# A change to a kernel

A Trainium2 kernel in raw Bass. Each change is traced through the code before it is run; then its result is given, and at the end why.

## The inputs

From the reference program:

~~~python
D_MODEL = 2048
BATCH = 1
SEQ = 256
DEPTH = 1
HEAD_DIM = 64
N_MIX_HEADS = D_MODEL // HEAD_DIM
A_HEADS = 3 * N_MIX_HEADS // 8
B_GROUPS = N_MIX_HEADS // 4
C_HEADS = N_MIX_HEADS - A_HEADS - B_GROUPS
A_WIDTH = A_HEADS * HEAD_DIM
B_WIDTH = B_GROUPS * HEAD_DIM
C_WIDTH = C_HEADS * HEAD_DIM
D_MIX = A_WIDTH + B_WIDTH + C_WIDTH
DILATED_PATTERNS = ((128, 1), (512, 4), (2048, 16))
BLOCK = 128
REL_BUCKETS = 32
REL_MAX_DISTANCE = 2048
CHUNK = 128
W_LORA = 64
A_LORA = 64
G_LORA = 256
C_LORA = W_LORA + A_LORA + G_LORA
C_IN_COLS = 3 * C_WIDTH + C_LORA
RWKV_GN_EPS = 64e-5
MEM_TOKENS = 256
MEM_HEADS = 4
MEM_HEAD_DIM = 128
MEM_INNER = MEM_HEADS * MEM_HEAD_DIM
D_FF = 5632
CONV_WIDTH = 3
IN_COLS = 3 * A_WIDTH + 2 * B_WIDTH + C_IN_COLS
NORM_EPS = 1e-6
NEG_INF = -1e30
DEPTH_2 = 2
GRID_W = 64
CTX_LEN = 256
D_MIX_2 = D_MODEL
D_CONV = D_MIX_2 // 4
D_ATTN = D_MIX_2 // 2
D_POOL = D_MIX_2 // 4
N_HEADS = 8
V_DIM = D_ATTN // N_HEADS
QK_DIM = V_DIM // 2
def setup_inputs(seed=0):
    out = dict(first_inputs(seed))
    for name, value in second_inputs(seed + 1).items():
        if name != "x":
            out[name + "_2"] = value
    return out
def setup_inputs(seed=0):
    import zlib
    import numpy as np
    out = dict(_drawn_inputs(seed))
    spreads = {}
    factors = {'rwkv_a0': 2.91,
     'rwkv_k_k': 38.327,
     'rwkv_ln_bias': 8.0,
     'ffn_conv_b': 6.769,
     'ctx_2': 4.477,
     'c_ctx_2': 2.921,
     'lam_q1_2': 8.0,
     'lam_k1_2': 8.0,
     'lam_q2_2': 64.0,
     'lam_k2_2': 64.0,
     'subln_g_2': 57.28,
     'pool_scale_2': 46.123}
    for name, (base, spread) in spreads.items():
        noise = np.random.default_rng([zlib.crc32(name.encode()), seed]).standard_normal(out[name].shape)
        drawn = base * np.exp(spread * noise) if base else spread * noise
        out[name] = jnp.asarray(drawn.astype(out[name].dtype))
    for name, factor in factors.items():
        out[name] = (out[name] * factor).astype(out[name].dtype)
    return out
~~~

## The kernel

This version passes the check below. Parts that the changes do not touch are left out, as marked.

~~~python
import math
from contextlib import ExitStack
import numpy as np
import concourse.bass as bass
from concourse import mybir
F32 = mybir.dt.float32
F32R = mybir.dt.float32r
ACT = mybir.ActivationFunctionType
ALU = mybir.AluOpType
AX = mybir.AxisListType
P = 128
T = 256
D = 2048
KC = D // P
HEAD = 64
A_TILES, B_TILES, C_TILES = 6, 4, 6
A_HEADS = 12
FF = 5632
FT = FF // P
MEM_HEADS = 4
SLOTS = 4
SLOT = KC * P
DOWN = FT // 4
RMS1_EPS, GN_EPS, RMS2_EPS, LN2_EPS = 1e-6, 64e-5, 1e-5, 1e-5
ALPHA = (2 * 2) ** 0.25
# ... lines 26 to 28 left out
TURN = [piece for m in range(4) for piece in [("mod", 4 * m + k) for k in range(4)] + [("in1", m)]]
# ... lines 30 to 49 stand in the diff
def conv_tile(n):
# ... lines 51 to 55 left out
GATE_TILES = [("a", h) for h in range(8)]
# ... lines 57 to 62 stand in the diff
for _layer in range(2):
    FREED.append([])
    for _j, (_kind, _) in enumerate(BESIDE[_layer]):
# ... lines 66 to 78 left out
for _name, _n in VECS:
# ... lines 80 to 101 left out
    scaled = np.log(np.maximum(dd, 1) / 16) / np.log(2048 / 16)
# ... lines 103 to 124 left out
        lo, hi = np.clip(tok - w // 2, 0, T), np.clip(tok + w - w // 2, 0, T)
# ... lines 126 to 129 left out
def build(nc, d):
    with ExitStack() as ctx:
        def sem(name):
            return ctx.enter_context(nc.semaphore(name))
# ... lines 134 to 137 left out
        class Memory:
            def __init__(self, stack, suffix, dtype):
                self.parts, start = [], 0
                for name, n in AREAS:
                    self.parts.append((start, start + n, stack.enter_context(nc.sbuf_tensor(name + suffix, [P, n], dtype))))
# ... lines 143 to 152 left out
        bk = [ctx.enter_context(nc.psum_tensor(f"bank{i}", [P, 512], F32)) for i in range(8)]
# ... lines 154 to 164 left out
        X_AT = whole.at
# ... lines 166 to 169 left out
        X, H, Y = ([tiles(a[:, s * KC * T:(s + 1) * KC * T]) for s in range(2)] for a in (x_all, h_all, y_all))
        H2 = h_all.rearrange("p (s t n) -> p t s n", s=2, n=T)
        X2 = x_all.rearrange("p (s t n) -> p t s n", s=2, n=T)
        Y2 = y_all.rearrange("p (s t n) -> p t s n", s=2, n=T)
        Z = tiles(z_all)
        HI_AT = whole.at
        whole.take(2 * SLOT)
        w_hi = [arena_r[:, HI_AT + i * SLOT:HI_AT + (i + 1) * SLOT] for i in range(2)]
        w_lo = [arena_r[:, i * SLOT:(i + 1) * SLOT] for i in range(SLOTS)]
        class Split:
            def __init__(self, full, hi, lo):
                def view(mem, start, streams):
                    a = mem[:, start:start + streams * KC * T]
                    return a.rearrange("p (s t n) -> p t s n", s=streams, n=T)
                (f_at, n), (h_at, _), (l_at, _) = full, hi, lo
                self.full, self.hi, self.lo = view(arena, f_at, n), view(arena_r, h_at, n), view(arena_r, l_at, n)
                self.hi_f = self.hi.bitcast(F32)
        kbase = whole.take(2 * P + 8)
        ident, ones, mod_sel = kbase[:, 0:P], kbase[:, P:2 * P], kbase[:, 2 * P:2 * P + 8]
        vecs = whole.take(NV)
        def vec(name):
            o, n = VOFF[name]
            return vecs[:, o:o + n]
        MOD = whole.take(96 * 2).rearrange("p (t s) -> p t s", s=2)
        lam = whole.take(16)
        stat = whole.take(512)
# ... lines 196 to 199 left out
        gemm_done, gemm_free = sem("gemm_done"), sem("gemm_free")
        sq_ready, sum_ready, var_ready, std_ready = (
            sem(n) for n in ("sq_ready", "sum_ready", "var_ready", "std_ready"))
        w_high, w_split, rhs_made, rhs_high, rhs_split = (
            sem(n) for n in ("w_high", "w_split", "rhs_made", "rhs_high", "rhs_split"))
# ... lines 205 to 207 left out
        def S(name):
            if name not in named:
                named[name] = sem(name)
            return named[name]
# ... lines 212 to 234 left out
        def at(view, i):
# ... lines 236 to 238 left out
        X0_AT, X1_AT, H0_AT, H1_AT, Y0_AT, Y1_AT = (X_AT + i * KC * T for i in range(6))
        Z28_AT = Z_AT + 28 * T
# ... lines 241 to 247 stand in the diff
        RHS["out21"].hi_f = RHS["out21"].hi.bitcast(F32)
        a1 = Area(H1_AT, KC * T)
# ... lines 250 to 255 left out
        g_line = h1.take(384)
# ... lines 257 to 299 left out
        ACT_FIRST = (0, 16, 32, FT)
# ... lines 301 to 306 left out
        Z5 = tiles(z_all, 512)
# ... lines 308 to 334 left out
        def _(sp):
            sp.dma_start(kbase, d["k_base"]).then_inc(S("base_loaded"), 16)
            for q in range(4):
                c = slice(q * KC * T // 4, (q + 1) * KC * T // 4)
# ... lines 339 to 345 stand in the diff
                    k = s - SLAB0[name]
                    if 0 <= k < ns:
# ... lines 348 to 353 left out
            def in_turn(kind, n, i):
                src, k = (d["w_in"], i * 4 + (23 + n)) if kind == "in1" else (d["w_mod"], i * 16 + n)
# ... lines 356 to 361 stand in the diff
                sp.dma_start(slot[k % SLOTS], d["w_in"][k, :, :]).then_inc(w_in_slot[k % SLOTS], 16)
            for kind, n in TURN:
                if kind == "in1":
                    sp.wait_ge(gemm_done, 23 + n)
# ... lines 366 to 370 left out
            with sp.Fori(0, 5) as i:
                for kind, n in TURN:
                    if kind == "in1":
                        sp.wait_ge(gemm_done, i * 4 + (23 + 4 + n))
                    else:
                        sp.wait_ge(S("mod_read"), i * 16 + (16 + n - SLOTS + 1))
                    in_turn(kind, n, i + 1)
# ... lines 378 to 384 stand in the diff
                                 src[at, :, :].rearrange("a p n -> p (a n)") if not isinstance(at, int) else src[at, :, :]
                                 ).then_inc(w_in_slot[(s0 + k) % SLOTS], 16)
# ... lines 387 to 392 left out
                full = (ns - SLOTS) // SLOTS
                if full >= 2:
                    with sp.Fori(0, full) as i:
                        for j in range(SLOTS):
                            done, count, per_turn = used(s0 + j)
                            sp.wait_ge(done, i * per_turn + count)
                            load(j, bass.ds(i * SLOTS + (SLOTS + off + j), 1))
                else:
                    full = 0
# ... lines 402 to 408 stand in the diff
        @block.gpsimd
# ... lines 410 to 415 stand in the diff
            load(sgu_w, d["sgu_w"], "sgu_loaded")
# ... lines 417 to 423 stand in the diff
            pool.wait_ge(S("line_stored"), 16)
            pool.wait_ge(gemm_done, TILE0["in1"] + 23)
# ... lines 426 to 455 left out
        def _(pe):
# ... lines 457 to 474 left out
            def colsum4(buf, width, bank):
                if all_sums[0]:
                    pe.wait_ge(S("sum_read"), all_sums[0] - (bank == 6))
                all_sums[0] += 1
                sums[0] += 4
                for k in range(KC):
                    if k % 4 == 0:
                        pe.wait_ge(sq_ready, sums[0] - 3 + k // 4)
                    part_sum(buf, width, bank, k)
                finish_sum(width, bank)
# ... lines 485 to 493 left out
            def part_sum(buf, width, bank, k):
                m = k % 4
# ... lines 496 to 505 stand in the diff
                def tile(j, i):
                    s = s0 + j
                    pe.wait_ge(w_in_slot[s % SLOTS], (i + (s // SLOTS + 1)) * 16)
# ... lines 509 to 550 left out
            def begin(name):
                rhs = RHS[name]
                order = [4 * q + m for q in OUT_ORDER for m in range(4)]
                for part in (order[0:3 * KC // 4], order[3 * KC // 4:]):
                    for j in range(2):
# ... lines 556 to 559 left out
                        for k in part:
# ... lines 561 to 563 left out
                            for m, (w, x) in enumerate(((w_hi[p % 2], rhs.hi), (w_hi[p % 2], rhs.lo), (w_lo[s % SLOTS], rhs.hi))):
                                last = mm(bk[t % 2][:, 0:rhs.hi.shape[2] * T], w[:, c], x[:, k],
# ... lines 566 to 579 stand in the diff
                    if kind == "in1":
                        bank = bk[(23 + n) % 2]
# ... lines 582 to 890 left out
                tiles_summed("out1", group, out1_sq)
            finish_sum(T, 7)
            memory = memory_tiles("kvb")
# ... lines 894 to 1025 left out
            def turned2(layer, t):
# ... lines 1027 to 1034 left out
                else:
# ... lines 1036 to 1038 left out
                        pe.wait_ge(S("v_token"), 8 * layer + t - 17)
# ... lines 1040 to 1045 stand in the diff
                    for comp in range(2):
                        rows = slice(64 * comp, 64 * comp + 64)
# ... lines 1048 to 1095 left out
            for layer in range(2):
                name = f"in2{layer}"
                for t in range(24):
                    if layer == 0:
# ... lines 1100 to 1103 left out
                        else:
                            if t == 12:
# ... lines 1106 to 1136 stand in the diff
                act.wait_ge(w_in_slot[s % SLOTS], (i * turn + (s // SLOTS + 1)) * 16)
                for half in (slice(0, n // 2), slice(n // 2, n)):
                    act.copy(w_hi[p % 2][:, half], slot[s % SLOTS][:, half]).then_inc(w_high, 1)
            def rhs_highs(name, quarters=range(4)):
                r = RHS[name]
                for q in quarters:
                    if name == "out20":
                        act.wait_ge(rhs_made, RHS0[name] + 1)
                    elif name == "out21" and q == OUT_ORDER[3]:
                        act.wait_ge(S("gated"), 16)
                    elif name != "out21":
                        act.wait_ge(rhs_made, RHS0[name] + (OUT1_ORDER.index(q) if name == "out1" else q) + 1)
                    act.copy(r.hi[:, 4 * q:4 * q + 4], r.full[:, 4 * q:4 * q + 4]).then_inc(rhs_high, 1)
# ... lines 1150 to 1181 left out
            def squares_of_x(add_norms):
                for q in range(4):
# ... lines 1184 to 1188 left out
                    f(H[0][:, c], X[0][:, c], ACT.Square).then_inc(sq_ready, 1)
            squares_of_x(0)
            root()
# ... lines 1192 to 1198 stand in the diff
                f(lora[0][0:64, :], Z[0:64, 44, :], ACT.Tanh)
# ... lines 1200 to 1202 left out
            evac("in1", lambda t: at(Z, t + 3) if isinstance(t, int) and t >= 21 else at(Z, t + 26), n=23,
                 between={22: lora_inputs})
# ... lines 1205 to 1459 left out
            for layer in range(2):
                name, w = f"in2{layer}", 512 // (layer + 1)
                ns = 2 - layer
                def z_to(o, width):
                    return lambda t: at(Z5[:, :, 0:width], t + o)
# ... lines 1465 to 1473 left out
                def beside2(j):
# ... lines 1475 to 1497 left out
                    if j == 30:
                        act.wait_ge(S("beside_dve"), 8 * (layer + 1))
# ... lines 1500 to 1507 stand in the diff
                    act.wait_ge(S("down_used"), 3 * 16)
# ... lines 1509 to 1511 left out
                    for q in range(4):
                        c = slice(4 * q, 4 * q + 4)
                        act.wait_ge(x_ready, 8 + q + 1)
                        for k in range(4 * q, 4 * q + 4):
                            last = f(H[0][:, k, :], X[0][:, k, :], ACT.Identity, scale=MOD[:, 16 + k, 0:1], bias=MOD[:, k, 0:1])
                        last.then_inc(rhs_made, 1)
# ... lines 1518 to 1530 stand in the diff
                        act.copy(RHS["in20_late"].hi[:, k:k + 2], RHS["in20"].hi[:, k:k + 2]).then_inc(S("hi_moved"), 1)
# ... lines 1532 to 1536 left out
                for step, (n, sd, h, keys, own) in enumerate(todo):
# ... lines 1538 to 1558 left out
                    f(own.t1, own.t1, ACT.Sqrt).then_inc(S("d_std"), 1)
                    for m in range(layer, PER[layer] - 1):
                        beside2(j + m)
# ... lines 1562 to 1573 stand in the diff
            step = Chain(dve, dve_step)
            counts = {"sum": 0, "std": 0}
            def stt(out, in0, scalar, in1, op0=ALU.mult, op1=ALU.mult):
                return v.scalar_tensor_tensor(out, in0, scalar, in1, op0, op1)
            def tt(out, in0, in1, op=ALU.mult):
                return v.tensor_tensor(out, in0, in1, op)
            def ts(out, in0, s1, s2=None, op0=ALU.mult, op1=ALU.add):
                if s2 is None:
                    return v.tensor_scalar(out, in0, s1, None, op0)
                return v.tensor_scalar(out, in0, s1, s2, op0, op1)
            def wait_sum():
# ... lines 1585 to 1603 stand in the diff
            def normed(dst, src, gain, n):
# ... lines 1605 to 1611 left out
            def low(name, t, i=0, halves=(0, 1)):
                s, p = SLAB0[name] + t, SPLIT0[name] + t
                n, turn = (DOWN * P, 16) if name == "down" else (SLOT, 8)
                for m in halves:
                    half = slice(m * n // 2, (m + 1) * n // 2)
                    dve.wait_ge(w_high, i * turn + (2 * p + m + 1))
                    last = tt(w_lo[s % SLOTS][:, half], slot[s % SLOTS][:, half], w_hi[p % 2].bitcast(F32)[:, half], ALU.subtract)
                if m:
                    last.then_inc(w_split, 1)
            def lows(name, first, n):
                turns(dve, n, lambda j, i: low(name, first + j, i))
            def rhs_low(name, q):
                r, c = RHS[name], slice(4 * q, 4 * q + 4)
                order = OUT_ORDER if name in ("out20", "out21") else OUT1_ORDER if name == "out1" else range(4)
                dve.wait_ge(rhs_high, RHS0[name] + order.index(q) + 1)
                tt(r.lo[:, c], r.full[:, c], r.hi_f[:, c], ALU.subtract).then_inc(rhs_split, 1)
            def rhs_made_and_split(name, make):
                for q in range(4):
                    make(q).then_inc(rhs_made, 1)
                    if q:
                        rhs_low(name, q - 1)
                rhs_low(name, 3)
            def norm_quarter(dst, src, gain):
                return lambda q: normed(dst[:, 4 * q:4 * q + 4], src[:, 4 * q:4 * q + 4], gain[:, 4 * q:4 * q + 4], 4)
            def gains(n):
# ... lines 1637 to 1650 stand in the diff
                init = 0.8 - 0.6 * math.exp(-0.3 * layer)
                step(ts(lam[:, 10 + layer:11 + layer], lam[:, 8 + layer:9 + layer], -1.0, -init))
# ... lines 1653 to 1687 left out
                    dve.sem_inc(S("sum_read"), 1)
# ... lines 1689 to 1731 left out
                    dve.sem_inc(S("sum_read"), 1)
                    step(v.reciprocal(stat[:, 0:T], stat[:, 0:T]))
                    normed(Z[:, 22:26], Z[:, 22:26], vec("gsn"), B_TILES).then_inc(S("g_normed"), 1)
                def gated(half):
                    dve.wait_ge(S("mixed"), half + 1)
                    for c in (2 * half, 2 * half + 1):
                        y = Y[0][:, 6 + c, :]
                        m = bk[6][:, (c % 2) * T:(c % 2 + 1) * T].rearrange("p (t n) -> p t n", n=P)
                        step(tt(y.rearrange("p (t n) -> p t n", n=P), m, spread(sgu_b[:, c, :], 2), ALU.add))
                        last = tt(y, y, Z[:, 18 + c, :])
                    last.then_inc(S("b_gated"), 1)
# ... lines 1743 to 1837 left out
                dve.sem_inc(S("sum_read"), 1)
# ... lines 1839 to 1953 left out
            def modulate(layer, s, quarter=None):
                m = MOD[:, layer * 48:layer * 48 + 48, s]
                for k in range(KC) if quarter is None else range(4 * quarter, 4 * quarter + 4):
                    last = ts(H[s][:, k, :], X[s][:, k, :], m[:, 16 + k:17 + k], m[:, k:k + 1])
                return last
            step(modulate(0, 1))
            dve.sem_inc(S("ctx_modulated"), 1)
# ... lines 1961 to 1966 stand in the diff
                out = f"out2{layer}"
                conv2 = vec("conv2")[:, 12 * layer:12 * layer + 12].rearrange("p (k c) -> p c k", c=4)
                def rope(t):
                    if t == 0:
                        dve.wait_ge(S("rope_loaded"), 16 * (layer + 1))
                    dve.wait_ge(S("rot"), 16 * layer + t + 1)
                    dve.wait_ge(S("roped"), 16 * layer + t) if 16 * layer + t else None
                    z = Z5[:, t, 0:T]
                    tt(rope_t1, z, rope_cos)
                    step(tt(rope_t2, bk[2 + t % 2][:, 0:T], rope_sin))
                    tt(z, rope_t1, rope_t2, ALU.add).then_inc(S("roped"), 1)
# ... lines 1978 to 2019 left out
                if layer == 0:
                    r = RHS[name]
                    for q in range(4):
# ... lines 2023 to 2027 left out
# ... lines 2028 to 2038 stand in the diff
# ... lines 2039 to 2099 left out
                dve.sem_inc(y_ready, 1)
                if layer == 0:
# ... lines 2102 to 2153 stand in the diff
# ... lines 2154 to 2166 left out
    lam = lambda x, y: np.concatenate([np.concatenate([a[x], a[y]]).T, zeros((64, 4), f)])
# ... lines 2168 to 2183 left out
    up = tiled(a["ffn_w_up"][0], KC)[order]
    down = tiled(a["ffn_w_down"][0], FT)
# ... lines 2186 to 2196 left out
        "w_in2": np.concatenate([tiled(w, KC)[o] for w, o in zip(a["w_in_2"], in2_order())]),
        "w_out2": np.concatenate([tiled(w, KC) for w in a["w_out_2"]]),
# ... lines 2199 to 2217 left out
~~~

## The check

Each version is built for the chip and then run in the instruction-level simulator with its race detector on. The run must end, and the outputs must be finite and agree with the reference within bounds. A version can fail by a data race, a semaphore race, a deadlock, NaN or inf, wrong values, a read of memory that it has not written, or a refusal by the build. The simulator fills memory that was never written with NaN and refuses most reads of bytes that still belong to an earlier tile.

## Change 1, to the kernel above

~~~diff
--- before.py
+++ after.py
@@ -30,20 +30,22 @@
 IN1_US, MOD_US = 0.434, 0.87
 BESIDE_TILES, BESIDE_SLABS = 23 + 6 * 4, 23 + 6 * 16
 STAGES = [("in1", BESIDE_TILES, BESIDE_SLABS), ("kva", 4, 4), ("out1", 16, 16), ("kvb", 4, 4), ("q", 4, 4), ("wo", 16, 4),
-          ("up", 88, 88), ("down", 16, 64), ("in20", 56, 56), ("out20", 16, 16), ("in21", 56, 56), ("out21", 16, 16)]
+          ("up", 88, 88), ("down", 16, 64), ("in20", 56, 56),
+          ("out20", 8, 8), ("out20_x", 8, 8), ("out20_ctx", 8, 8), ("in21", 56, 56), ("out21", 16, 16)]
 TILE0, SLAB0 = {}, {}
 _t = _s = 0
 for _name, _nt, _ns in STAGES:
     TILE0[_name], SLAB0[_name] = _t, _s
     _t, _s = _t + _nt, _s + _ns
 TILES = {name: nt for name, nt, _ in STAGES}
-SPLIT = [("in1", 0, 23), ("out1", 0, 16), ("q", 0, 4), ("up", 0, 88), ("down", 0, 64), ("in20", 1, 55), ("out20", 0, 16),
+SPLIT = [("in1", 0, 23), ("out1", 0, 16), ("q", 0, 4), ("up", 0, 88), ("down", 0, 64), ("in20", 1, 55), ("out20", 0, 8),
+         ("out20_x", 0, 8), ("out20_ctx", 0, 8),
          ("in21", 0, 56), ("in21_ctx", 0, 0), ("out21", 0, 16)]
 SPLIT0, RHS0, _n = {}, {}, 0
 for _name, _first, _nt in SPLIT:
     SPLIT0[_name] = _n - _first
     _n += _nt
-for _i, _name in enumerate(n for n, _, _ in SPLIT if n != "down"):
+for _i, _name in enumerate(n for n, _, _ in SPLIT if n not in ("down", "out20_x", "out20_ctx")):
     RHS0[_name] = 4 * _i
 OUT1_ORDER = (3, 2, 0, 1)
 HEAD_LIST = [[(0, h) for h in range(8)] + [(1, h) for h in range(8)], [(0, h) for h in range(8)]]
@@ -57,6 +59,7 @@
 BESIDE = [CONV_TILES + POOL_TILES + GATE_TILES, POOL_TILES + CONV_TILES + GATE_TILES]
 POOL_STEP = [11, 2]
 OUT_ORDER = (0, 3, 1, 2)
+RESIDUAL = [[(1, 2, 3, 4), (1, 2, 5, 6)], [(7, 8, 9, 10)]]
 PER = [2, 4]
 FREED = []
 _act = _dve = 0
@@ -241,7 +244,8 @@
         RHS = {"in1": Split((H0_AT, 1), (Y0_AT, 1), (Z_AT, 1)), "out1": Split((Y0_AT, 1), (H0_AT, 1), (Y0_AT, 1)),
                "q": Split((H0_AT, 1), (Z28_AT, 1), (H0_AT, 1)),
                "up": Split((H0_AT, 1), (Y0_AT, 1), (H0_AT, 1)), "in20": Split((H0_AT, 2), (Y0_AT, 2), (X0_AT, 2)),
-               "in20_late": Split((H0_AT, 2), (H0_AT, 2), (X0_AT, 2)), "out20": Split((Y0_AT, 2), (H0_AT, 2), (Y0_AT, 2)), "in21": Split((H0_AT, 1), (Y0_AT, 1), (H0_AT, 1)),
+               "in20_late": Split((H0_AT, 2), (H0_AT, 2), (X0_AT, 2)), "out20": Split((Y0_AT, 2), (H0_AT, 2), (Y0_AT, 2)),
+               "out20_x": Split((Y0_AT, 1), (H0_AT, 1), (Y0_AT, 1)), "out20_ctx": Split((Y1_AT, 1), (H1_AT, 1), (Y1_AT, 1)), "in21": Split((H0_AT, 1), (Y0_AT, 1), (H0_AT, 1)),
                "in21_ctx": Split((H1_AT, 1), (Y1_AT, 1), (H1_AT, 1)), "in21_both": Split((H0_AT, 2), (Y0_AT, 2), (H0_AT, 2)),
                "out21": Split((Y1_AT, 1), (H0_AT, 1), (Y1_AT, 1))}
         RHS["out21"].hi = arena_r[:, Z_AT:Z_AT + 2 * KC * T].rearrange("p (t a s n) -> p t a s n", a=2, s=1, n=T)[:, :, 1]
@@ -339,7 +343,8 @@
                 sp.dma_start(x_all[:, c], d["xT"][:, c]).then_inc(S(f"x_loaded{q}"), 16)
             sp.dma_start(vecs, d["vecs"]).then_inc(loaded, 16)
             WEIGHTS = {"in1": "w_in", "kva": "w_kv", "out1": "w_out", "kvb": "w_kv", "q": "w_q", "wo": "w_o",
-                       "up": "w_up", "down": "w_down", "in20": "w_in2", "out20": "w_out2", "in21": "w_in2",
+                       "up": "w_up", "down": "w_down", "in20": "w_in2", "out20": "w_out2", "out20_x": "w_out2",
+                       "out20_ctx": "w_out2", "in21": "w_in2",
                        "out21": "w_out2"}
             def used(s):
                 for name, nt, ns in STAGES:
@@ -356,6 +361,7 @@
                 to, done = (slot_in, S("w_in_extra")) if kind == "in1" else (slot[(23 + n) % SLOTS], w_in_slot[(23 + n) % SLOTS])
                 sp.dma_start(to, src[k, :, :] if isinstance(k, int) else
                              src[bass.ds(k, 1), :, :].rearrange("a p n -> p (a n)")).then_inc(done, 16)
+            sp.wait_ge(S("x_loaded3"), 16)
             for k in range(23):
                 if k >= SLOTS:
                     sp.wait_ge(gemm_done, k - SLOTS + 1)
@@ -378,7 +384,7 @@
             sp.wait_ge(S("mem_loaded"), 16)
             for name, nt, ns in STAGES[1:]:
                 src, s0, t0 = d[WEIGHTS[name]], SLAB0[name], TILE0[name]
-                off = ns if name in ("kvb", "in21", "out21") else 0
+                off = ns if name in ("kvb", "out20_x", "out20_ctx", "in21", "out21") else 0
                 size = src.shape[2]
                 def load(k, at):
                     sp.dma_start(slot[(s0 + k) % SLOTS][:, 0:size],
@@ -402,7 +408,10 @@
                 for k in range(SLOTS + SLOTS * full, ns):
                     one(k)
             for q in range(4):
-                sp.wait_ge(S("result"), q + 1)
+                if q < 3:
+                    sp.wait_ge(S("result"), q + 1)
+                else:
+                    sp.wait_ge(S("ln_made"), 13)
                 c = slice(q * KC * T // 4, (q + 1) * KC * T // 4)
                 sp.dma_start(d["out"][:, c], x_all[:, c]).then_inc(S("stored"), 16)
             sp.wait_ge(S("stored"), 64)
@@ -410,6 +419,7 @@
         def _(pool):
             def load(dst, src, name):
                 pool.dma_start(dst, src).then_inc(S(name), 16)
+            pool.wait_ge(S("x_loaded3"), 16)
             load(kmix, d["k_mix"], "mix_loaded")
             load(krw, d["k_rwkv"], "rwkv_loaded")
             load(ups, d["ups"], "rwkv_loaded")
@@ -417,7 +427,7 @@
             for g in range(8):
                 load(sgu_b[64 * (g % 2):64 * (g % 2) + 64, g // 2, :], d["sgu_b"][g:g + 1, :].to_broadcast([64, P]),
                      "sgu_loaded")
-            pool.wait_ge(S("line_ready"), 1)
+            pool.wait_ge(S("lam_line_made"), 2)
             pool.dma_start(d["skew"].rearrange("(h p n) -> h p n", p=P, n=384),
                            g_line[0:A_HEADS, :].rearrange("h (a n) -> h a n", a=1).to_broadcast([A_HEADS, P, 384])
                            ).then_inc(S("line_stored"), 16)
@@ -496,10 +506,10 @@
                 last = mm(bk[bank][32 * m:32 * m + 32, 0:width], ones[:, 0:32], buf[:, k], start=(k < 4), stop=(k >= KC - 4))
                 if k == KC - 1:
                     last.then_inc(S("part_ready"), 1)
-            def finish_sum(width, bank):
+            def finish_sum(width, bank, at=0):
                 parts[0] += 1
                 pe.wait_ge(S("part_copied"), parts[0])
-                mm(bk[bank][:, 0:width], ones, stat[:, 0:width], start=True, stop=True).then_inc(sum_ready, 1)
+                mm(bk[bank][:, 0:width], ones, stat[:, at:at + width], start=True, stop=True).then_inc(sum_ready, 1)
             def gemm(name, rhs, width, chunks=KC, first=0, n=None, opening=None):
                 n = TILES[name] if n is None else n
                 t0, s0 = TILE0[name] + first, SLAB0[name] + first
@@ -566,14 +576,49 @@
                                           start=(k == order[0] and m == 0), stop=(k == order[-1] and m == 2))
                             if k == order[-1]:
                                 last.then_inc(gemm_done, 1)
+            def tile3(name, t, rhs, between={}, opening=None):
+                r = RHS[rhs]
+                n, p, sl = TILE0[name] + t, SPLIT0[name] + t, SLAB0[name] + t
+                pe.wait_ge(w_split, p + 1)
+                pe.wait_ge(gemm_free, n - 1)
+                hi, lo = w_hi[p % 2], w_lo[sl % SLOTS]
+                for k in range(KC):
+                    if k in between:
+                        between[k]()
+                    if opening is not None and k % 4 == 0:
+                        pe.wait_ge(rhs_split, opening + k // 4 + 1)
+                    c = slice(k * P, (k + 1) * P)
+                    mm(bk[n % 2][:, 0:T], hi[:, c], r.hi[:, k], start=(k == 0), stop=False)
+                    mm(bk[n % 2][:, 0:T], hi[:, c], r.lo[:, k], start=False, stop=False)
+                    last = mm(bk[n % 2][:, 0:T], lo[:, c], r.hi[:, k], start=False, stop=(k == KC - 1))
+                last.then_inc(gemm_done, 1)
+            def x_summed(layer, s, group):
+                if group == 0:
+                    pe.wait_ge(S("sum_read"), all_sums[0])
+                    all_sums[0] += 1
+                pe.wait_ge(S("residual"), RESIDUAL[layer][s][group])
+                for k in range(4 * group, 4 * group + 4):
+                    part_sum(X[s], T, 7, k)
+            def squares_summed(s, group):
+                if group == 0:
+                    pe.wait_ge(S("sum_read"), all_sums[0] - 1)
+                    all_sums[0] += 1
+                    sums[0] += 4
+                pe.wait_ge(sq_ready, sums[0] - 3 + group)
+                for k in range(4 * group, 4 * group + 4):
+                    part_sum(H[s], T, 6, k)
+            def ln_between(s):
+                return {0: {6: lambda: x_summed(0, s, 3), 11: lambda: finish_sum(T, 7, s * T)},
+                        2: {0: lambda: (squares_summed(s, 0), squares_summed(s, 1)), 3: lambda: squares_summed(s, 2),
+                            7: lambda: squares_summed(s, 3), 13: lambda: finish_sum(T, 6, s * T)}}
             pe.wait_ge(S("base_loaded"), 16)
             colsum4(H[0], T, 7)
             pe.wait_ge(loaded, 16)
             pe.wait_ge(S("mix_loaded"), 16)
             mm(bk[2][0:A_HEADS, 0:384], vec("table")[0:33, :], kmix[0:33, 0:384], start=True, stop=True
-               ).then_inc(S("line_mm"), 1)
-            pe.wait_ge(S("lam_prod"), 1)
-            mm(bk[3][:, 0:4], ones, lam[:, 0:4], start=True, stop=True).then_inc(S("lam_mm"), 1)
+               ).then_inc(S("line_lam_mm"), 1)
+            pe.wait_ge(S("lam_line_made"), 1)
+            mm(bk[3][:, 0:4], ones, lam[:, 0:4], start=True, stop=True).then_inc(S("line_lam_mm"), 1)
             gemm3("in1", 0, 23)
             def projection1(i):
                 for kind, n in TURN:
@@ -1040,6 +1085,10 @@
                     for c in range(4):
                         last = nc.tensor.transpose(b[:, c * P:(c + 1) * P], Z5[:, t, c * P:(c + 1) * P], ident)
                     last.then_inc(S("v_turned"), 1)
+            def turned_at(layer, t):
+                if layer == 0 or t >= 16:
+                    return [t - 1] if t else []
+                return [m for m in (2 * t - 16, 2 * t - 15) if 0 <= m < t]
             def scores(n, sd, h, keys):
                 o = sd * T
                 for qt in range(2):
@@ -1106,31 +1155,45 @@
                                 pe.wait_ge(S("hi_moved"), 8)
                             gemm3(name, t, 1, rhs=name if t < 12 else "in20_late")
                     elif t < 8:
-                        gemm3(name, t, 1, rhs=None if t == 0 else name)
+                        tile3(name, t, name, ln_between(1).get(t, {}), RHS0[name] if t == 0 else None)
                     else:
                         if t == 8:
                             pe.wait_ge(rhs_split, RHS0["in21_ctx"] + 4)
                         gemm3(name, t, 1, rhs="in21_both")
-                    if t:
-                        turned2(layer, t - 1)
+                    for m in turned_at(layer, t):
+                        turned2(layer, m)
                     if t == 22:
                         scores(*heads_of(layer)[0][0:4])
                 heads(layer)
                 out = f"out2{layer}"
                 begin(out)
-                gemm3(out, 2, 14, rhs=out)
-                w = 512 if layer == 0 else T
-                src = X2 if layer == 0 else X[0]
-                colsum4(src, w, 7)
-                colsum4(H2 if layer == 0 else H[0], w, 6)
+                if layer == 0:
+                    gemm3(out, 2, 6, rhs=out)
+                    groups = {1: {0: lambda: x_summed(0, 0, 0)}, 2: {0: lambda: x_summed(0, 0, 1)}, 6: {8: lambda: x_summed(0, 0, 2)}}
+                    for t in range(8):
+                        tile3("out20_x", t, "out20_x", groups.get(t, {}))
+                    groups = {4: {0: lambda: x_summed(0, 1, 0)}, 5: {0: lambda: x_summed(0, 1, 1)}, 6: {8: lambda: x_summed(0, 1, 2)},
+                              **ln_between(0)}
+                    for t in range(8):
+                        tile3("out20_ctx", t, "out20_ctx", groups.get(t, {}))
+                else:
+                    for t in range(2, 16):
+                        gemm3(out, t, 1, rhs=out)
+                        if t % 4 == 1:
+                            x_summed(1, 0, t // 4 - 1)
+                    x_summed(1, 0, 3)
+                    finish_sum(T, 7)
+                    for q in range(4):
+                        squares_summed(0, q)
+                    finish_sum(T, 6)
         @block.scalar
         def _(act):
             f = nc.scalar.activation
             stds = [0]
-            def root(w=T):
+            def root(w=T, at=0):
                 stds[0] += 1
                 act.wait_ge(var_ready, stds[0])
-                f(stat[:, 0:w], stat[:, 0:w], ACT.Sqrt).then_inc(std_ready, 1)
+                f(stat[:, at:at + w], stat[:, at:at + w], ACT.Sqrt).then_inc(std_ready, 1)
             def high(name, t, i=0):
                 s, p = SLAB0[name] + t, SPLIT0[name] + t
                 n, turn = (DOWN * P, 2) if name == "down" else (SLOT, 1)
@@ -1192,7 +1255,7 @@
             high("in1", 0)
             rhs_highs("in1")
             high("in1", 1)
-            act.wait_ge(S("lam_mm"), 1)
+            act.wait_ge(S("line_lam_mm"), 2)
             f(lam[:, 4:8], bk[3][:, 0:4], ACT.Exp).then_inc(S("lam_exp"), 1)
             def lora_inputs():
                 act.wait_ge(S("lora_mixed"), 1)
@@ -1500,8 +1563,45 @@
                         last.then_inc(gemm_free, 31)
                     else:
                         last.then_inc(S(FREED[layer][j][0]), 1)
+                def gated(s, t, done, columns):
+                    gate = MOD[:, layer * 48 + 32 + t:layer * 48 + 33 + t, s]
+                    return f(Z5[:, t, s * T:(s + 1) * T], bk[done % 2][:, columns:columns + T], ACT.Identity, scale=gate)
+                def squared(s, q, of=0):
+                    act.wait_ge(S("centred"), 4 * (s + 2 * of) + q + 1)
+                    f(H[s][:, 4 * q:4 * q + 4], X[s][:, 4 * q:4 * q + 4], ACT.Square).then_inc(sq_ready, 1)
+                def modulated(s, q):
+                    act.wait_ge(S("ln_made"), 4 * s + q + 1)
+                    for k in range(4 * q, 4 * q + 4):
+                        last = f(H[s][:, k, :], X[s][:, k, :], ACT.Identity, scale=MOD[:, 64 + k, s:s + 1], bias=MOD[:, 48 + k, s:s + 1])
+                    last.then_inc(rhs_made, 1)
+                def modulated_high(s, q):
+                    r = RHS[("in21", "in21_ctx")[s]]
+                    act.wait_ge(rhs_made, RHS0[("in21", "in21_ctx")[s]] + q + 1)
+                    act.copy(r.hi[:, 4 * q:4 * q + 4], r.full[:, 4 * q:4 * q + 4]).then_inc(rhs_high, 1)
+                def normed_beside(s, stage, evacuate):
+                    for t in range(8):
+                        if t == 1:
+                            squared(s, 3)
+                        act.wait_ge(gemm_done, TILE0[stage] + t + 1)
+                        if t == 7 and s == 0:
+                            evacuate(t)
+                            high(stage, t + 2)
+                        else:
+                            high(stage, t + 2)
+                            evacuate(t)
+                        if t == 0:
+                            for q in range(3):
+                                squared(s, q)
+                        if t == 1:
+                            root(T, s * T)
+                        if 0 <= t - 3 < 4:
+                            modulated_high(s, t - 3)
+                        if 0 <= t - 2 < 4:
+                            modulated(s, t - 2)
+                def query_out(t):
+                    act.copy(Z5[:, t, 0:T], bk[(TILE0["in21"] + t) % 2][:, 0:T]).then_inc(gemm_free, 1)
                 if layer:
-                    rhs_highs(name)
+                    normed_beside(1, "in21", query_out)
                 else:
                     r = RHS[name]
                     act.wait_ge(S("ctx_modulated"), 1)
@@ -1518,13 +1618,10 @@
                         act.wait_ge(rhs_made, RHS0[name] + q + 1)
                         act.copy(r.hi[:, c, 0], r.full[:, c, 0]).then_inc(rhs_high, 1)
                     high(name, 1)
-                for t in range(24):
-                    if layer == 1 and 1 <= t <= 4:
-                        rhs_highs("in21_ctx", (t - 1,))
+                for t in range(8 * layer, 24):
                     act.wait_ge(gemm_done, TILE0[name] + t + 1)
                     high(name, t + 2)
-                    width = w if t < 8 else 512
-                    act.copy(Z5[:, t, 0:width], bk[(TILE0[name] + t) % 2][:, 0:width]).then_inc(gemm_free, 1)
+                    act.copy(Z5[:, t, :], bk[(TILE0[name] + t) % 2][:, :]).then_inc(gemm_free, 1)
                     if layer == 0 and 2 <= t < 10:
                         act.wait_ge(rhs_split, RHS0[name] + 4)
                         k = 2 * (t - 2)
@@ -1562,12 +1659,37 @@
                 beside2(31)
                 name = f"out2{layer}"
                 rhs_highs(name, OUT_ORDER if layer == 0 else OUT_ORDER[3:])
-                evac(name, z_to(0, w), width=w, then=(("in21", 0), ("in21", 1)) if layer == 0 else ())
-                for q in range(4):
-                    act.wait_ge(S("centred"), 4 * layer + q + 1)
-                    c = slice(4 * q, 4 * q + 4)
-                    f(H2[:, c, 0:ns], X2[:, c, 0:ns], ACT.Square).then_inc(sq_ready, 1)
-                root(w)
+                if layer == 0:
+                    for t in range(8):
+                        done = TILE0[name] + t
+                        act.wait_ge(gemm_done, done + 1)
+                        high(name, t + 2)
+                        gated(0, t, done, 0)
+                        gated(1, t, done, T).then_inc(gemm_free, 1)
+                    for t in range(8):
+                        done = TILE0["out20_x"] + t
+                        act.wait_ge(gemm_done, done + 1)
+                        if t < 7:
+                            high("out20_x", t + 2)
+                        gated(0, 8 + t, done, 0).then_inc(gemm_free, 1)
+                    high("out20_ctx", 1)
+                    normed_beside(0, "out20_ctx", lambda t: gated(1, 8 + t, TILE0["out20_ctx"] + t, 0).then_inc(gemm_free, 1))
+                else:
+                    for t in range(KC):
+                        done = TILE0[name] + t
+                        act.wait_ge(gemm_done, done + 1)
+                        if t < KC - 2:
+                            high(name, t + 2)
+                        gated(0, t, done, 0).then_inc(gemm_free, 1)
+                    for q in range(4):
+                        squared(0, q, 1)
+                    root()
+                    for q in range(3):
+                        act.wait_ge(S("ln_made"), 8 + q + 1)
+                        for t in range(4 * q, 4 * q + 4):
+                            last = f(X[0][:, t, :], X[0][:, t, :], ACT.Identity, scale=vec("lng")[:, KC + t:KC + t + 1],
+                                     bias=vec("lnb")[:, KC + t:KC + t + 1])
+                        last.then_inc(S("result"), 1)
         @block.vector
         def _(dve):
             v = nc.vector
@@ -1585,19 +1707,19 @@
                 counts["sum"] += 1
                 dve.wait_ge(sum_ready, counts["sum"])
             gathered = [0]
-            def gather(w, bank):
+            def gather(w, bank, at=0, of=1):
                 gathered[0] += 1
                 dve.wait_ge(S("part_ready"), gathered[0])
-                ts(stat[:, 0:w], bk[bank][:, 0:w], 1.0 / 32).then_inc(S("part_copied"), 1)
-            def rstd(n, eps, w=T, bank=7, parts=False):
-                if parts or bank == 6:
+                ts(stat[:, at:at + w], bk[bank][:, 0:w], 1.0 / (32 * of)).then_inc(S("part_copied"), 1)
+            def rstd(n, eps, w=T, bank=7, parts=False, at=0):
+                if parts:
                     gather(w, bank)
                 wait_sum()
-                ts(stat[:, 0:w], bk[bank][:, 0:w], 1.0 / n, eps).then_inc(var_ready, 1)
+                ts(stat[:, at:at + w], bk[bank][:, 0:w], 1.0 / n, eps).then_inc(var_ready, 1)
                 counts["std"] += 1
                 dve.wait_ge(std_ready, counts["std"])
                 dve.sem_inc(S("sum_read"), 1)
-                step(v.reciprocal(stat[:, 0:w], stat[:, 0:w]))
+                step(v.reciprocal(stat[:, at:at + w], stat[:, at:at + w]))
             def spread(ap, times):
                 one = ap.rearrange("p (a n) -> p a n", a=1)
                 return one.to_broadcast([P, times, ap.shape[1]]) if times > 1 else one
@@ -1637,14 +1759,14 @@
                 return vec("g")[:, n * KC:(n + 1) * KC]
             dve.wait_ge(S("base_loaded"), 16)
             dve.wait_ge(loaded, 16)
-            tt(lam[:, 0:4], vec("lamq"), vec("lamk")).then_inc(S("lam_prod"), 1)
+            tt(lam[:, 0:4], vec("lamq"), vec("lamk")).then_inc(S("lam_line_made"), 1)
             rstd(D, RMS1_EPS, parts=True)
             low("in1", 0)
             rhs_made_and_split("in1", norm_quarter(H[0], X[0], gains(0)))
             low("in1", 1)
-            dve.wait_ge(S("lam_prod"), 1)
-            dve.wait_ge(S("line_mm"), 1)
-            v.tensor_copy(g_line[0:A_HEADS, :], bk[2][0:A_HEADS, 0:384]).then_inc(S("line_ready"), 1)
+            dve.wait_ge(S("lam_line_made"), 1)
+            dve.wait_ge(S("line_lam_mm"), 1)
+            v.tensor_copy(g_line[0:A_HEADS, :], bk[2][0:A_HEADS, 0:384]).then_inc(S("lam_line_made"), 1)
             dve.wait_ge(S("lam_exp"), 1)
             step(tt(lam[:, 8:10], lam[:, 4:6], lam[:, 6:8], ALU.subtract))
             for layer in range(2):
@@ -1961,6 +2083,61 @@
             rstd(D, RMS1_EPS)
             for q in range(4):
                 add_quarter(Y[0], gains(5), q)
+            def fold_affine():
+                for s in range(2):
+                    scale, shift, both = MOD[:, 64:80, s], MOD[:, 48:64, s], stat[:, T:T + KC]
+                    step(tt(both, vec("lnb")[:, 0:KC], scale))
+                    step(tt(shift, shift, both, ALU.add))
+                    step(tt(scale, scale, vec("lng")[:, 0:KC]))
+            def residual(s, t, stage, n):
+                dve.wait_ge(gemm_free, TILE0[stage] + n + 1)
+                return stt(X[s][:, t, :], X[s][:, t, :], ALPHA, Z5[:, t, s * T:(s + 1) * T], op1=ALU.add)
+            def ln_centre(layer, s, quarters):
+                mean = spread(bk[7][:, 0:T], 4)
+                for q in quarters:
+                    c = slice(4 * q, 4 * q + 4)
+                    tt(X[s][:, c], X[s][:, c], mean, ALU.subtract).then_inc(S("centred"), 1)
+                if q == 3:
+                    dve.wait_ge(S("centred"), 4 * (s + 2 * layer) + 4)
+                    dve.sem_inc(S("sum_read"), 1)
+            def ln_normed(s, q):
+                c = slice(4 * q, 4 * q + 4)
+                tt(X[s][:, c], X[s][:, c], spread(stat[:, s * T:(s + 1) * T], 4)).then_inc(S("ln_made"), 1)
+            def normed_beside(s, before, stage, after):
+                rhs = ("in21", "in21_ctx")[s]
+                residual(s, 15, before, 7).then_inc(S("residual"), 1)
+                low(stage, 1, halves=(0,))
+                if s == 1:
+                    rhs_low("in21", 3)
+                gather(T, 7, s * T, D)
+                low(stage, 1, halves=(1,))
+                wait_sum()
+                ln_centre(0, s, (0, 1, 2))
+                after(0)
+                low(stage, 2)
+                ln_centre(0, s, (3,))
+                after(1)
+                low(stage, 3, halves=(0,))
+                gather(T, 6, s * T)
+                low(stage, 3, halves=(1,))
+                rstd(D, LN2_EPS, T, 6, at=s * T)
+                ln_normed(s, 0)
+                after(2)
+                low(stage, 4)
+                ln_normed(s, 1)
+                after(3)
+                low(stage, 5)
+                ln_normed(s, 2)
+                ln_normed(s, 3)
+                after(4)
+                low(stage, 6)
+                rhs_low(rhs, 0)
+                after(5)
+                low(stage, 7)
+                rhs_low(rhs, 1)
+                after(6)
+                low(stage, 8)
+                rhs_low(rhs, 2)
             for layer in range(2):
                 ns, w = 2 - layer, 512 // (layer + 1)
                 name = f"in2{layer}"
@@ -2028,11 +2205,19 @@
                         tt(r.lo[:, c, 1], r.full[:, c, 1], r.hi_f[:, c, 1], ALU.subtract).then_inc(rhs_split, 1)
                     low(name, 1)
                 todo = heads_of(layer)
-                for t in range(24):
-                    if layer == 0 or t >= 4:
-                        low(name, t + 2)
-                    if 1 <= t <= 16:
+                for t in range(7 * layer, 24):
+                    low(name, t + 2)
+                    if layer == 0 and 1 <= t <= 16:
                         rope(t - 1)
+                    if layer == 0 and t == 3:
+                        fold_affine()
+                    if layer == 1 and 8 <= t <= 16:
+                        for m in [15] if t == 16 else range(2 * t - 16, min(2 * t - 14, t)):
+                            rope(m)
+                    if layer == 1 and 9 <= t <= 12:
+                        for k in range(4 * t - 36, 4 * t - 32):
+                            last = ts(X[0][:, k, :], X[0][:, k, :], vec("lng")[:, k:k + 1], vec("lnb")[:, k:k + 1])
+                        step(last)
                     if t == 22:
                         maxima(*todo[0])
                         combined(*todo[0])
@@ -2102,52 +2287,44 @@
                     dve.sem_inc(rhs_made, 4)
                 for q in OUT_ORDER[3 * layer:]:
                     rhs_low(out, q)
-                lows(out, 2, 2)
                 if layer == 0:
                     dve.wait_ge(S("x_back"), 32)
-                for t in range(KC):
-                    dve.wait_ge(gemm_free, TILE0[f"out2{layer}"] + t + 1)
-                    for s in range(ns):
-                        z = Z5[:, t, s * T:(s + 1) * T]
-                        gate = MOD[:, layer * 48 + 32 + t:layer * 48 + 33 + t, s]
-                        step(ts(z, z, gate))
-                        last = stt(X[s][:, t, :], X[s][:, t, :], ALPHA, z, op1=ALU.add)
-                    step(last)
-                    if t < KC - 4:
-                        low(out, t + 4)
-                dve.sem_inc(sq_ready, 4)
-                if layer == 0:
-                    lows("in21", 0, 2)
-                gather(w, 7)
-                wait_sum()
-                mean = bk[7][:, 0:w].rearrange("p (s n) -> p s n", n=T)
-                for t in range(KC):
-                    last = stt(X2[:, t, 0:ns], mean, -1.0 / D, X2[:, t, 0:ns], op1=ALU.add)
-                    if t % 4 == 3:
-                        last.then_inc(S("centred"), 1)
-                dve.wait_ge(S("centred"), 4 * layer + 4)
-                dve.sem_inc(S("sum_read"), 1)
-                rstd(D, LN2_EPS, w, bank=6)
-                def scaled(s, q):
-                    for t in range(4 * q, 4 * q + 4):
-                        lg = vec("lng")[:, KC * layer + t:KC * layer + t + 1]
-                        last = stt(X[s][:, t, :], X[s][:, t, :], lg, stat[:, s * T:(s + 1) * T])
-                    step(last)
-                    for t in range(4 * q, 4 * q + 4):
-                        last = ts(X[s][:, t, :], X[s][:, t, :], vec("lnb")[:, KC * layer + t:KC * layer + t + 1], op0=ALU.add)
-                    return last
-                def scaled_and_modulated(s, q):
-                    step(scaled(s, q))
-                    return modulate(1, s, q)
-                if layer == 0:
-                    rhs_made_and_split("in21", lambda q: scaled_and_modulated(0, q))
+                    for t in range(8):
+                        low(out, t + 2)
+                        residual(0, t, out, t)
+                        last = residual(1, t, out, t)
+                        if t % 4 == 3:
+                            last.then_inc(S("residual"), 1)
+                    for t in range(7):
+                        low("out20_x", t + 2)
+                        last = residual(0, 8 + t, "out20_x", t)
+                        if t == 3:
+                            last.then_inc(S("residual"), 1)
+                    def ctx_residual(t):
+                        last = residual(1, 8 + t, "out20_ctx", t)
+                        if t == 3:
+                            last.then_inc(S("residual"), 1)
+                    normed_beside(0, "out20_x", "out20_ctx", ctx_residual)
+                    normed_beside(1, "out20_ctx", "in21", lambda t: None)
+                    rhs_low("in21_ctx", 3)
+                else:
+                    for t in range(KC):
+                        if t < KC - 2:
+                            low(out, t + 2)
+                        last = residual(0, t, out, t)
+                        if t % 4 == 3:
+                            last.then_inc(S("residual"), 1)
+                    gather(T, 7, 0, D)
+                    wait_sum()
+                    ln_centre(1, 0, range(4))
+                    gather(T, 6)
+                    rstd(D, LN2_EPS, T, 6)
                     for q in range(4):
-                        scaled_and_modulated(1, q).then_inc(rhs_made, 1)
-                        low("in21", 2 + q)
-                        rhs_low("in21_ctx", q)
-                else:
-                    for q in range(4):
-                        scaled(0, q).then_inc(S("result"), 1)
+                        ln_normed(0, q)
+                    dve.wait_ge(S("ln_made"), 12)
+                    for t in range(12, KC):
+                        last = ts(X[0][:, t, :], X[0][:, t, :], vec("lng")[:, KC + t:KC + t + 1], vec("lnb")[:, KC + t:KC + t + 1])
+                    last.then_inc(S("ln_made"), 1)
 def tiled(w, chunks):
     k, n = w.shape
     return np.ascontiguousarray(w.reshape(chunks, P, n // P, P).transpose(2, 1, 0, 3).reshape(n // P, P, chunks * P))
~~~

### Trace

1. The hunks in order.
- Stage tables: out20 becomes out20 (8 tiles), out20_x (8) and out20_ctx (8). SPLIT follows, and RHS0 skips the two new names.
- RESIDUAL lists thresholds. RHS gains two one-stream views.
- SP: weight names, an `x_loaded3` wait, `off` for the new stages, and the last store on `ln_made` 13.
- Pool: `x_loaded3` wait, and `lam_line_made` 2.
- PE: `finish_sum` offset, `tile3`, `x_summed`, `squares_summed`, `ln_between`, merged `line_lam_mm`, `turned_at`, and a new output order.
- ACT: root offset, gating during evacuation, squares, modulation, and final affine for three quarters.
- DVE: `gather` offset and divisor, `rstd`, `fold_affine`, `residual`, `ln_centre`, `ln_normed`, `normed_beside`, new loops.

2. Do the merged semaphores admit a wrong increment? `lam_line_made`: both increments are on DVE. The first is the lam product; the second is the g_line copy, which follows `wait_ge(S("line_lam_mm"), 1)`. `line_lam_mm`: both are PE matmuls, completing in program order by the Trainium skill's TensorE page. The table mm gives 1 and the lam mm gives 2. ACT asks 2, Pool asks 2, PE asks 1. There is no cycle: table mm, lam mm after the product, copy after the table mm.

3. Weights. out20 loads w_out2 0..7. With `off` = ns = 8, out20_x loads 8..15 and out20_ctx 8..15 again. in21's tile and slab starts both move by 8, so bank parity and slot modulo stay. `full` = (8-4)//4 = 1, which takes the `else` branch to `full = 0`, and `range(4, 8)` uses `one`. Its body is left out.

4. Weight split order, indices relative to out20. ACT out20 t=7 makes high 9. out20_x t=0..6 makes 10..16, and t=7 none. `high("out20_ctx", 1)` makes 17. `normed_beside(0)` makes ctx 2..9, where ctx 8 and 9 are in21 0 and 1. `normed_beside(1)` makes in21 2..9, and the loop from t=8 makes 10 on. DVE: the first loop gives 2..9, the next 10..16. `normed_beside(0)` gives ctx 1..8, `normed_beside(1)` gives in21 1..8, and the loop from t=7 starts at 9. Each index occurs once. A split half with m=0 does not increment `w_split`; m=1 does.

5. Residual thresholds. The first loop gives 1 at t=3 and 2 at t=7, after both streams. out20_x t=3 gives 3, `residual(0, 15)` 4, ctx t=3 5, `residual(1, 15)` 6. RESIDUAL[0] is (1,2,3,4) and (1,2,5,6). Layer 1 gives 7..10. All match.

6. Does PE stall against DVE? out20_x t=2 first waits for low index 10, which DVE issues after residual count 2. ctx t=0, k=6 needs residual 4, issued before `low(stage, 1)`. DVE `gather` then needs group 3, whose weights were split already. `finish_sum` at k=11 needs `part_copied`, given by that gather. DVE's `wait_sum` follows.

7. ACT in that window. t=0: high 2, evacuate, then squares 0..2 on `centred` 1..3, which DVE gives before `after(0)`. DVE's `low(2)` finds its high done. t=1: `squared(s, 3)` needs `centred` 4, given after `low(stage, 2)`. Then high 3, evacuate, and root waits for `var_ready`. PE t=2 sums squares with tile 2 split, and DVE gathers after half of low 3. ACT had made high 3 before root. No cycle appears.

8. Later trips. `ln_normed(s, 0)` gives the count for ACT t=2's `modulated(s, 0)`. ACT t=3 makes its high, and DVE takes `rhs_low(rhs, 0)` after low 6, made at ACT t=4. Quarter 3's high is at t=6, and its low comes in the next call before the gather. PE in21 t=0, k=12 waits for that fourth split; DVE gives it before waiting on PE's k=11 sum. k=6 needs residual 6, earlier still. PE ctx t=6, k=8 needs residual 5, from `after(3)`.

9. Are buffers free? Squares write H0 after ctx tile 0 is done, so out20_x has finished with H0 and Y0. ctx reads H1 and Y1. in21 hi goes to Y0, lo to H0. For s=1, squares write H1 after in21 tile 0, past ctx. `query_out` writes Z5 tiles 0..7, whose residual reads preceded the splits PE waited for. ctx gates write Z5 halves T..2T. In layer 1, out21's hi is the other half of Z5, disjoint from 0..T.

10. PSUM banks. DVE reads bank 7 as the mean; PE rewrites stream 0's mean only at ctx t=4, after `sum_read` covers both the mean and the rstd. Bank 6 waits for all but the newest sum, and its sq_ready groups follow centring. `tt` has one PSUM input, which is legal. Partial sums start for k<4, one in each quadrant, away from the gemm banks 0 and 1.

11. Counts and values. `centred`: 4, 8, 12; layer 1 waits `4*(0+2)+q+1`, i.e. 9..12. `sq_ready` drops the manual 4 and PE no longer counts it for X. The divisor 1/(32·D) times the ones sum gives the mean. The variance gather keeps 1/32.

12. Folding. n·g+b modulated is n·(g·scale)+(b·scale+shift). `fold_affine` uses the old scale for shift, then multiplies scale. It touches MOD 48..79; layer 1 gates are 80..95. `stat[:, T:T+KC]` is scratch there, each step waited. X[0] receives its own affine at t=9..12, k=0..15, after ACT's modulating reads were ordered through `rhs_high`.

13. Same-engine hazards on DVE. Centring reads residuals through PE's residual wait and the sum. `ln_normed` follows `wait_ge(S("centred"), ...)` and the stepped reciprocal. ACT's square reads precede root, which DVE waits on.

14. Rope order in layer 1. PE turns 0,1 at t=8, 2,3 at t=9, 14 at t=15, 15 at t=16. DVE's `[15] if t == 16 else range(2 * t - 16, min(2 * t - 14, t))` gives the same. The body of `turned2` and the second rope load's guard are left out.

15. `rstd` no longer gathers for bank 6 unless asked. Both printed bank-6 callers gather explicitly. Other callers are in left-out lines.

16. Finish. `ln_made` is 8, then 12, then 13 after tiles 12..15. ACT finishes tiles 0..11 after 9, 10, 11 and gives `result` 1..3. SP's four waits match, with disjoint tiles.

17. Weighing: no printed line gives a fault. The riskiest new access is PE's rewriting of bank 7 at ctx t=4 while DVE may still read the mean; `pe.wait_ge(S("sum_read"), all_sums[0])` closes it. What remains is in unseen guards around layer 1's scratch and rope loads. A pass is the forecast.

Verdict before the run: it passes the check (chance of passing: 80 in 100).

### Result

The version passed the check. It also gave the right result on a Trainium2 chip.

## Why change 1 passed

A near version deadlocked:

~~~text
DeadlockException: Deadlock detected!
simulate(): machine quiescent with 48 timeline(s) still parked — deadlock:
  core 0 I-10681: parked on SemWait { wait: SyncWait { sync_type: semaphore, id: 107, ant_name: Some("sq_ready"), wait_mode: sem_ge_imm, wait_value: Some(21), wait_reg: None }, receive_overhead_ns: 29 }
  core 0 I-16706: parked on SemWait { wait: SyncWait { sync_type: semaphore, id: 254, ant_name: Some("centred"), wait_mode: sem_ge_imm, wait_value: Some(13), wait_reg: None }, receive_overhead_ns: 8 }
[cut]
~~~

From that version to this one:

~~~diff
--- before.py
+++ after.py
@@ -1567,6 +1567,6 @@
                     gate = MOD[:, layer * 48 + 32 + t:layer * 48 + 33 + t, s]
                     return f(Z5[:, t, s * T:(s + 1) * T], bk[done % 2][:, columns:columns + T], ACT.Identity, scale=gate)
-                def squared(s, q):
-                    act.wait_ge(S("centred"), 4 * (s + 2 * layer) + q + 1)
+                def squared(s, q, of=0):
+                    act.wait_ge(S("centred"), 4 * (s + 2 * of) + q + 1)
                     f(H[s][:, 4 * q:4 * q + 4], X[s][:, 4 * q:4 * q + 4], ACT.Square).then_inc(sq_ready, 1)
                 def modulated(s, q):
@@ -1683,5 +1683,5 @@
                         gated(0, t, done, 0).then_inc(gemm_free, 1)
                     for q in range(4):
-                        squared(0, q)
+                        squared(0, q, 1)
                     root()
                     for q in range(3):
~~~

The place most easily broken is the `centred` count. ACT calls `normed_beside(1, "in21", query_out)` in its layer 1 pass, while the matching centring, `ln_centre(0, s, ...)` with s = 1, runs on DVE in the layer 0 pass. DVE issues four increments per centring: 1..4 for stream 0, 5..8 for stream 1, and 9..12 for layer 1.

This version waits `4 * (s + 2 * of) + q + 1`. With `of=0` and s = 1 that is 5..8; `squared(0, q, 1)` waits 9..12. Both fit.

The near version used `layer`. Its call for s = 1 computed 4 * (1 + 2) + 0 + 1 = 13. The code makes only 12 increments in all, and the last four come after in21. The message shows a wait on `centred` at 13, which fits only that call. ACT then never issues the squares, so the wait on `sq_ready` at 21, likely PE's `squares_summed(1, 0)`, stays parked.

The deciding rule comes from the code: a wait must not ask for more increments than can be issued before it. The message confirms it. The simulator and the chip run both show the pass; the near version on a chip: not run.

The trace in hindsight. The forecast was right. Step 11 came closest to deciding it: it recounted `centred` as 4, 8, 12 and layer 1's waits as 9..12, but never put s = 1 into ACT's wait. That call gives 5..8. Step 7 traced only stream 0's waits, "squares 0..2 on `centred` 1..3", and step 8 passed to the second call without returning to them, so the riskiest threshold stayed unchecked. Step 17 named the bank 7 rewrite instead, which is ordered as it says.

Steps 3, 14 and 15 rested partly on left-out lines: the body of `one`, `turned2` with the rope guard, and other `rstd` callers. The pass settles these for the simulator, and the chip run gave the right result.

To carry over. When two engines each define their own half of one stage, and one engine calls its half in one layer's pass while the other engine calls its half in the other layer's pass, compute each call's semaphore threshold from its own arguments and compare it with the increments issued by then.
